# A change to a kernel

A Trainium2 kernel in Tile. Each change is traced through the code before it is run; then its result is given, and at the end why.

## The inputs

From the reference program:

~~~python
D_MODEL = 1024
BATCH = 1
SEQ = 512
DEPTH = 2
N_A_LAYERS = DEPTH // 2
N_B_LAYERS = DEPTH - N_A_LAYERS
HEAD_DIM = 64
MIX_WIDTH = D_MODEL
MEM_HEADS = 4
MEM_WIDTH = MEM_HEADS * HEAD_DIM
MAIN_WIDTH = MIX_WIDTH - MEM_WIDTH
CHUNK = 128
A_GROUPS = 6
A_GROUP_DIM = MAIN_WIDTH // A_GROUPS
FOX_HEADS = MAIN_WIDTH // HEAD_DIM
Q_BLOCK = 128
N_MEM = 256
D_FF = -(-8 * D_MODEL // (3 * 256)) * 256
RMS_EPS = 1e-6
LN_EPS = 1e-5
FORGET_BIAS = 4.0
kernel_name = "yoco_gmlp_fox_memory_hybrid"
_drawn_inputs = setup_inputs
def setup_inputs(seed: int = 0) -> dict:
    key = jax.random.key(seed)
    ks = jax.random.split(key, 24)
    f32 = jnp.float32
    def dense(k, shape, fan_in):
        return jax.random.normal(k, shape, f32) * (fan_in ** -0.5)
    def gain(k, shape):
        return 1.0 + 0.05 * jax.random.normal(k, shape, f32)
    x = jax.random.normal(ks[0], (BATCH, SEQ, D_MODEL), f32)
    mem = jax.random.normal(ks[1], (BATCH, N_MEM, D_MODEL), f32)
    w_shared_kv = jnp.concatenate([
        dense(ks[19], (D_MODEL, 2 * MAIN_WIDTH), D_MODEL),
        0.1 * dense(ks[20], (D_MODEL, FOX_HEADS), D_MODEL)], axis=-1)
    return {
        'x': x,
        'mem': mem,
        'ln_mix_pre': gain(ks[2], (DEPTH, D_MODEL)),
        'ln_mix_post': gain(ks[3], (DEPTH, D_MODEL)),
        'ln_ffn_pre': gain(ks[4], (DEPTH, D_MODEL)),
        'ln_ffn_post': gain(ks[5], (DEPTH, D_MODEL)),
        'ln_mem': gain(ks[6], (DEPTH, D_MODEL)),
        'w_mem_kv': dense(ks[7], (DEPTH, D_MODEL, 2 * MEM_WIDTH), D_MODEL),
        'w_out': dense(ks[8], (DEPTH, MIX_WIDTH, D_MODEL), MIX_WIDTH),
        'w_ffn_gate': dense(ks[9], (DEPTH, D_MODEL, D_FF), D_MODEL),
        'w_ffn_up': dense(ks[10], (DEPTH, D_MODEL, D_FF), D_MODEL),
        'w_ffn_down': dense(ks[11], (DEPTH, D_FF, D_MODEL), D_FF),
        'w_in_a': dense(ks[12], (N_A_LAYERS, D_MODEL, 2 * MAIN_WIDTH + MEM_WIDTH), D_MODEL),
        'w_spatial': dense(ks[13], (N_A_LAYERS, A_GROUPS, CHUNK, CHUNK), CHUNK),
        'b_spatial': 1.0 + 0.05 * jax.random.normal(ks[14], (N_A_LAYERS, A_GROUPS, CHUNK), f32),
        'ln_v_g': gain(ks[15], (N_A_LAYERS, MAIN_WIDTH)),
        'ln_v_b': 0.02 * jax.random.normal(ks[16], (N_A_LAYERS, MAIN_WIDTH), f32),
        'ln_shared': gain(ks[17], (D_MODEL,)),
        'w_shared_kv': w_shared_kv,
        'b_forget': FORGET_BIAS + 0.1 * jax.random.normal(ks[18], (FOX_HEADS,), f32),
        'w_in_b': dense(ks[21], (N_B_LAYERS, D_MODEL, MAIN_WIDTH + MEM_WIDTH), D_MODEL),
    }
def setup_inputs(seed=0):
    import zlib
    import numpy as np
    out = dict(_drawn_inputs(seed))
    spreads = {}
    factors = {'ln_mem': 5.18,
     'ln_v_b': 5.969,
     'b_forget': 28.472,
     'b_spatial': 2.788,
     'ln_v_g': 4.021,
     'ln_shared': 8.0}
    for name, (base, spread) in spreads.items():
        noise = np.random.default_rng([zlib.crc32(name.encode()), seed]).standard_normal(out[name].shape)
        drawn = base * np.exp(spread * noise) if base else spread * noise
        out[name] = jnp.asarray(drawn.astype(out[name].dtype))
    for name, factor in factors.items():
        out[name] = (out[name] * factor).astype(out[name].dtype)
    return out
~~~

## The kernel

This version passes the check below. Parts that the changes do not touch are left out, as marked.

~~~python
from contextlib import ExitStack, contextmanager
from itertools import cycle
import concourse.bass as bass
import concourse.tile as tile
from concourse import mybir
from concourse._compat import with_exitstack
F32 = mybir.dt.float32
F32R = mybir.dt.float32r
BF16 = mybir.dt.bfloat16
AF = mybir.ActivationFunctionType
ALU = mybir.AluOpType
AX = mybir.AxisListType
PSUM = bass.MemoryType.PSUM
P = 128
T = 512
D = 1024
KT = 8
TB = T // P
NMEM = 256
# ... lines 20 to 27 left out
WIDE = 256 + HEADS
# ... lines 29 to 33 left out
def hybrid(ctx: ExitStack, tc: tile.TileContext, i: dict, out: bass.AP):
# ... lines 35 to 38 left out
    tp = ctx.enter_context(tc.tile_pool(name="temps", bufs=4))
    wp = ctx.enter_context(tc.tile_pool(name="weights", bufs=4))
    sp = ctx.enter_context(tc.tile_pool(name="small", bufs=8))
    pp = ctx.enter_context(tc.tile_pool(name="psum", bufs=3, space=PSUM))
    hp = ctx.enter_context(tc.tile_pool(name="rows", bufs=1))
    dp = ctx.enter_context(tc.tile_pool(name="scratch", bufs=1, space=bass.MemoryType.DRAM))
    n_of = {}
    last_load, last_exp, last_split, last_hi, last_turn = ([None] for _ in range(5))
    def name(s):
        n_of[s] = n_of.get(s, 0) + 1
        return f"{s}_{n_of[s]}"
    def act(s, dt=F32R, shape=(P, T)):
        return ap.tile(list(shape), dt, tag="a", name=name(s))
# ... lines 52 to 65 left out
    for _ in range(9):
# ... lines 67 to 96 left out
    def pair_of_parts(n=512, aside=False):
        if aside:
            return act("whi"), act("wlo")
        return tuple(wp.tile([P, 2 * WIDE], F32R, tag=t, name=name("w" + t), bufs=8)[:, :n] for t in ("hi", "lo"))
    def cut(pair, w):
        return [(pair[0][:, d : d + w], pair[1][:, d : d + w]) for d in range(0, pair[0].shape[1], w)]
    def raw_tile():
        return wp.tile([P, 1024], F32, tag="raw", name=name("raw"), bufs=4)
    def loaded(src, raw=None):
        raw = raw_tile() if raw is None else raw
        load(raw, src)
        return raw
    def prepared(src, shape, eng=None):
        raw = wp.tile([P, 1024], F32, tag="raw", name=name("raw"), bufs=4)
        n = shape[0] * shape[1]
        dst = raw[:, :n].rearrange("p (a b) -> p a b", a=src.shape[1]) if len(src.shape) == 3 else raw[:, :n]
        load(dst, src)
        return weight_parts(raw, shape, eng)
    def weight_parts(raw, shape, eng=None):
        n = shape[0] * shape[1]
        parts = []
        for d in range(0, n, 512):
            pair = pair_of_parts(min(512, n - d))
            split(raw[:, d : min(d + 512, n)], *pair, eng)
            parts += cut(pair, shape[1])
        return parts
    two_sums, to_sum, credit, last_pow, last_scale = {}, [], [0, 0], [], []
    def load(dst, src):
        last_load[0] = nc.sync.dma_start(dst, src)
        credit[1] += credit[0]
        if credit[1] >= 1:
            credit[1] -= 1
            sums_ahead()
    def sums_ahead():
        if not to_sum:
            return
        w, layer, m = to_sum.pop(0)
        both = two_sums[w, layer, m] = dp.tile([P, 1040], F32, tag=name("sums"), name=name("sums"))[:, :1024]
        with behind(last_load[0]):
            if w == "w_out":
                four = both.rearrange("p (m k c) -> p m k c", m=4, k=2)
                c = slice(256 * m, 256 * m + 128)
                for dh in range(2):
                    nc.sync.dma_start(four[:, :, dh, :],
                                      i[w][layer, 4 * dh : 4 * dh + 4, :, c].rearrange("m p c -> p m c"))
                more = i[w][layer, 4:8, :, 256 * m : 256 * m + 256].rearrange("m p c -> p m c")
                G.dma_start(both.rearrange("p (m c) -> p m c", m=4), more, accum_op=ALU.add)
            elif w == "w_down":
                four = both.rearrange("p (m k c) -> p m k c", m=4, k=2)
                for dh in range(2):
                    nc.sync.dma_start(four[:, :, dh, :],
                                      i[w][layer, 4 * dh : 4 * dh + 4, :, m, :].rearrange("m p c -> p m c"))
                more = i[w][layer, 4:8, :, m : m + 2, :].rearrange("m p k c -> p m (k c)")
                with behind(*(last_pow if m == 2 else ())):
                    G.dma_start(both.rearrange("p (m c) -> p m c", m=4), more, accum_op=ALU.add)
            else:
# ... lines 153 to 171 stand in the diff
    def token_products(o, x, w, tb, start, stop):
        c = slice(tb * P, (tb + 1) * P)
        mm3(o.rearrange("p (m c) -> p m c", c=P), (x[0][:, c], x[1][:, c]), w, start, stop)
    def mm3(o, w, x, start, stop, more=False):
        PE.matmul(o, w[0], x[0], start=start, stop=False, skip_group_check=more)
        PE.matmul(o, w[0], x[1], start=False, stop=False, skip_group_check=more)
        return PE.matmul(o, w[1], x[0], start=False, stop=stop, skip_group_check=more)
    def group(ws, xs, cols, tags, nk=KT, what="ps", after={}, lag=0):
        c0, c1 = cols
        outs = [ps(t, (P, c1 - c0), s=what) for t in tags]
        def step(b, k):
            return mm3(outs[b], ws[b][k], (xs[k][0][:, c0:c1], xs[k][1][:, c0:c1]), k == 0, k == nk - 1)
        last = len(ws) - 1
        for k in range(nk):
            for b in range(last):
                end = step(b, k)
            for x in range(0 if k == lag else k, k + 1) if k >= lag else ():
                end = step(last, x)
            if k in after:
                with behind(end):
                    after[k]()
        return outs
    def queue(blocks):
        fs, loads = [], {}
        for load, some in blocks:
            loads.setdefault(max(len(fs) - 3, 0), []).append(load)
            fs += some
        def run(n):
            for f in (*loads.get(n, ()), fs[n]):
                f()
        return [lambda n=n: run(n) for n in range(len(fs))]
    def take(pieces, n):
        some = pieces[:n]
        del pieces[:n]
        return some
    @contextmanager
    def behind(*some):
        with ExitStack() as stack:
            for x in some:
                stack.enter_context(tc.issue_after(x.ins))
            yield
    def later(src_dst):
        with tc.issue_after(last_load[0].ins):
            for dst, src in src_dst:
                nc.sync.dma_start(dst, src)
    def split(src, hi, lo, eng=None):
        last_hi[0] = A.copy(hi, src)
        last_split[0] = last_hi[0], (eng or V).tensor_sub(lo, src, hi)
    def scaled_parts(src, g, hi, lo):
        last_hi[0] = A.activation(hi, src, AF.Copy, scale=g)
        return V.scalar_tensor_tensor(out=lo, in0=src, scalar=g, in1=hi, op0=ALU.mult, op1=ALU.subtract)
# ... lines 223 to 227 left out
    class Norm:
# ... lines 229 to 239 left out
        def finish(self, cols):
# ... lines 241 to 244 left out
            for tb in tbs:
                some = self.sums(tb, cols)
# ... lines 247 to 251 left out
        def sums(self, tb, cols):
# ... lines 253 to 260 left out
    class PairNorm(Norm):
# ... lines 262 to 273 left out
        def sums(self, tb, cols):
# ... lines 275 to 279 left out
    def normed_parts(block, k, cols, hi, lo):
        c0, c1 = cols
        return scaled_parts(h[:, k, c0:c1], gain(block, k), hi[:, c0:c1], lo[:, c0:c1])
    def parts(s):
        return [(act(f"{s}hi"), act(f"{s}lo")) for _ in range(KT)]
# ... lines 285 to 287 left out
    def load_mem():
        tiles = [plain("mem", (P, 2, NMEM)) for _ in range(KT // 2)]
        for k2, t in enumerate(tiles):
            nc.sync.dma_start(t, i["mem"][:, 2 * k2 : 2 * k2 + 2, :])
        return tiles
# ... lines 293 to 307 left out
    def mem_inputs(layer, memt):
        xs = []
        for k in range(KT):
            t = act("mparts", shape=(P, 2, NMEM))
            scaled_parts(memt[k // 2][:, k % 2, :], gain(G_MEM + layer, k), t[:, 0, :], t[:, 1, :])
            xs.append((t[:, 0, :], t[:, 1, :]))
        return xs
    def mem_project(layer, xs, wk):
        keys = []
        wv = [prepared(i["w_mem_v"][layer, kh], (4, 256)) for kh in range(2)]
        for m in range(2):
# ... lines 319 to 321 left out
            for j in range(2):
                own, other = rows(j)
                both = act("memk", shape=(P, 2, NMEM))
                A.copy(both[own, 0, :], kf[own, :])
                V.tensor_sub(both[own, 1, :], kf[own, :], both[own, 0, :])
                if layer:
                    G.dma_start(both[other, :, :].bitcast(F32), both[own, :, :].bitcast(F32))
                else:
                    A.copy(both[other, 0, :], kf[own, :])
                    V.tensor_sub(both[other, 1, :], kf[own, :], both[own, 0, :])
                keys.append(both)
        vals = []
        for mt in range(2):
# ... lines 335 to 341 left out
            vals.append(act("memv", shape=(P, MH, 2, 64)))
            split(vf.rearrange("p (a b) -> p a b", a=MH), vals[mt][:, :, 0, :], vals[mt][:, :, 1, :])
        return keys, vals
    def store(src, mixed, m):
        mixed[m] = act("mixedhi"), act("mixedlo")
        split(src, *mixed[m])
    joined = {}
    def join(o, mixed, m, j, whole=None):
        own, _ = rows(j)
# ... lines 351 to 357 left out
        if j:
            return (lambda: whole(m, joined[m])) if whole else lambda: split(joined[m], *mixed[m])
    class Softmax:
# ... lines 361 to 374 left out
        def turn(self, n, pieces):
            tr = ps("tr", s="tr")
            hi, lo = temp("pT", dt=F32R), temp("pT", dt=F32R)
# ... lines 378 to 380 left out
            split(tr[:, :w], hi[:, :w], lo[:, :w])
            last_turn[0] = last_hi[0]
            self.tr[n] = hi, lo
# ... lines 384 to 408 left out
    class FoxHead(Softmax):
# ... lines 410 to 414 left out
        def logits(self, tb):
            qa, qc, ka, kc = self.parts
# ... lines 417 to 447 left out
    def attend(heads, before={}, between={}):
# ... lines 449 to 451 left out
        for n, u in enumerate(list(heads) + [None]):
# ... lines 453 to 456 left out
            for what in steps:
# ... lines 458 to 463 left out
                elif what[0] in "SN":
                    if u:
                        (u.logits if what[0] == "S" else u.norm)(x)
                elif r and x in r.blocks:
                    rest = (r.transpose if what[0] == "T" else r.values)(x)
                    if rest:
                        late.append(rest)
# ... lines 471 to 474 left out
    def mem_heads(layer, q, mixed, whole=None):
        heads = [MemHead(layer, pr, j, q, mixed, whole) for pr in range(2) for j in range(2)]
        return heads
    def layer_a():
        a = parts("a")
        pre = Norm()
        wq, w0 = ([], []), []
        raws = [wp.tile([P, 1024], F32, tag="raw", name=name("raw"), bufs=4) for _ in range(4)]
        def some_weights(raw, src, half, parts, w):
            c = slice(512 * half, 512 * half + 512)
            last_load[0] = nc.sync.dma_start(raw[:, c], src[:, c])
            pair = pair_of_parts()
            split(raw[:, c], *pair)
            parts.extend(cut(pair, w))
        def first_rows():
            pair = pair_of_parts()
            w = raws[2][:, :512]
# ... lines 492 to 496 left out
            for k in range(2):
                hi, lo = (t[:, 256 * k : 256 * k + 256] for t in pair)
                with behind(*ends):
                    V.tensor_copy(hi, w[:, 256 * k : 256 * k + 256])
                    V.tensor_sub(lo, w[:, 256 * k : 256 * k + 256], hi)
                ends = [normed_parts(G_MIX_PRE, k, cols, *a[k]) for cols in ((FULL,) if k else HALVES)]
            w0.extend(cut(pair, 256))
        def query_weights(m, half):
            some_weights(raws[m], i["w_a_q"][m], half, wq[m], P)
        def first_value_weights(n):
            some_weights(raws[2 + n // 2], i["w_a_v"][0, n // 2], n % 2, w0, 256)
# ... lines 508 to 549 left out
        def value_block(j):
            w, o = [], []
            def load():
                for kh in range(2):
                    w.extend(prepared(i["w_a_v"][j, kh], (4, 256)))
            def piece(tk, kh):
                if kh == 0:
                    o.append(ps("mm", (P, 256), s="v"))
# ... lines 558 to 564 left out
            return load, [lambda tk=tk, kh=kh: piece(tk, kh) for tk in range(TB) for kh in range(2)]
        with tc.tile_pool(name="sgu", bufs=1) as lp:
# ... lines 567 to 584 left out
            qf = [plain("q") for _ in range(2)]
# ... lines 586 to 594 left out
            q = [(act("q"), act("q")) for _ in range(2)]
            for f, pair in zip(qf, q):
                stacked(f, FULL, pair)
            mem_kv.append(mem_project(0, xs, wk))
# ... lines 599 to 604 left out
            wsf = wp.tile([P, 1024], F32, tag="raw", name="wsf", bufs=4)
# ... lines 606 to 610 left out
            def spatial_parts():
                for g in range(0, NG, 2):
                    both = wp.tile([P, 2 * WIDE], F32R, tag="hi" if g else "lo", name=name("whi"), bufs=8)[:, :512] \
                        .rearrange("p (a b c) -> p a b c", a=2, b=2)
                    split(wsf[:, g * P : (g + 2) * P].rearrange("p (a c) -> p a c", a=2), both[:, :, 0, :], both[:, :, 1, :])
                    two_ws.append(both)
                    ws.extend(both[:, n] for n in range(2))
            def spatial_bias():
# ... lines 619 to 621 left out
                for n, both in enumerate(two_ws):
                    o = ps("lg", (P, 2, P), s="rows")
                    for part in range(2):
                        PE.matmul(o, tri[:, 384:], both[:, :, part, :], start=part == 0, stop=part == 1)
# ... lines 626 to 635 left out
            def gate_weights(n):
                while len(wu) < min(n, NG):
                    wu.append(prepared(i["w_a_u"][len(wu)], (KT, P)))
            def gate_piece(k):
                if k == 0:
                    gate_weights(1)
                    gate.append(ps("mm"))
                mm3(gate[0], wu[0][k], a[k], k == 0, k == KT - 1)
            def gate_inputs(m):
                gate_weights(m + 2)
                [o] = group([wu[m]], a, FULL, ["lg"]) if m else gate
                us.append(plain("u"))
# ... lines 648 to 650 left out
            to_sum.extend(("w_out", 0, q) for q in range(2))
            pairs = OutPairs(0)
            between[1].append(sums_ahead)
            between[2].append(sums_ahead)
            between[1].append(spatial_parts)
            between[3].append(spatial_bias)
            between[4] = [lambda k=k: gate_piece(k) for k in range(KT)]
            attend(mem_heads(0, q, mixed, pairs.whole), between=between)
# ... lines 659 to 670 left out
            def normed(j):
                for tp2 in range(2):
                    vt = vg[j, tp2]
                    for n in range(2):
                        tk = 2 * tp2 + n
                        if n:
                            A.activation(vt[:, n, :], vt[:, n, :], AF.Identity, bias=nb[:, tk : tk + 1],
                                         scale=rv[:, tk : tk + 1])
                        else:
                            V.tensor_scalar(out=vt[:, n, :], in0=vt[:, n, :], scalar1=mv[:, tk, 0:1],
                                            scalar2=rv[:, tk : tk + 1], op0=ALU.subtract, op1=ALU.mult)
                    hi, lo = act("vhi", shape=(P, 2, 256)), act("vlo", shape=(P, 2, 256))
                    split(vt, hi, lo)
                    vp[j, tp2] = (hi, lo)
            def spatial(g):
                t = temp("s", (P, TB, P))
                c = slice((g % 2) * P, (g % 2 + 1) * P)
                for tp2 in range(2):
                    o = ps("mm", (P, 2, 2, P), s="s")
                    hi, lo = vp[g // 2, tp2]
                    for n in range(2):
                        PE.matmul(o[:, n], hi[:, n, c], ws[g], start=True, stop=False)
                        PE.matmul(o[:, n, 1, :], lo[:, n, c], ws[g][:, 0, :], start=False, stop=True)
                    two = t[:, 2 * tp2 : 2 * tp2 + 2, :]
                    V.scalar_tensor_tensor(out=two, in0=o[:, :, 0, :], scalar=vcols[:, g : g + 1],
                                           in1=bsp[:, g, :].unsqueeze(1).to_broadcast([P, 2, P]),
                                           op0=ALU.mult, op1=ALU.add)
                    V.scalar_tensor_tensor(out=two, in0=o[:, :, 1, :], scalar=vcols[:, g : g + 1], in1=two,
                                           op0=ALU.mult, op1=ALU.add)
                t2 = temp("sgu")
                V.tensor_mul(t2, t.rearrange("p a b -> p (a b)"), us[g])
                if g < 2:
                    pairs.whole(g, t2)
                else:
                    store(t2, mixed, g)
            to_sum.extend(("w_gate", 0, 6 + 2 * j) for j in range(8))
            credit[0] = 0.5
            gate_inputs(0)
            stats()
            gate_inputs(1)
            normed(0)
            gate_inputs(2)
            normed(1)
            normed(2)
# ... lines 715 to 722 stand in the diff
            for g in range(3, NG):
                spatial(g)
                for f in take(more, 5 if g < NG - 1 else 4):
                    f()
        return mix_tail(0, mixed, pairs.ys)
    def tail_of(xs, load, ys, eps=None, last=False, turned_sign=False):
        ws, tail_split = {}, [None]
        nk = len(xs)
        ss, v, r = small("ss", 12), small("v"), small("r")
        def tail(tb, halfway=None, ahead=None):
            if not ws:
                for dh in range(2):
                    for kp in range(nk // 2):
                        ws[kp, dh] = load(kp, dh, dh == 1)
                tail_split[0] = last_split[0]
            c = slice(tb, tb + 1)
            final = last and tb == TB - 1
            two = small("two", 1) if final else None
            with_gain = [temp("yg") for _ in range(2)] if final else None
            at = [(0, 0, 4), (1, 0, 2), (1, 2, 4)] if final else [(0, 0, 4), (1, 0, 4)]
            for n, (dh, m0, m1) in enumerate(at):
                o = ps("lg" if dh and m0 == 0 else "mm", s="y")
                cols = slice(m0 * P, m1 * P)
                for k in range(nk):
                    w = [part[:, m0:m1, :] for part in ws[k // 2, dh][k % 2]]
                    token_products(o[:, cols], xs[k], w, tb, k == 0, k == nk - 1)
                y = ys[tb][dh][:, cols]
                (V.tensor_sub if turned_sign and dh else V.tensor_add)(y, o[:, cols], y)
                junk = temp("sq", (P, T), "sq", 3, BF16)
                one = ss[:, 3 * tb + n : 3 * tb + n + 1]
                if final and n == len(at) - 1:
                    V.tensor_tensor_reduce(out=junk[:, cols], in0=y, in1=y, scale=1.0 / D, scalar=two,
                                           op0=ALU.mult, op1=ALU.add, accum_out=v[:, c])
                    rows = ps("lg", s="rows")
                    for k in range(4):
                        PE.transpose(rows[:, k * P : (k + 1) * P], h[:, k, tb * P : (tb + 1) * P], ident)
                    o = ps("mm", s="idle")
                    for x in range(8):
                        PE.transpose(o[:, x % 4 * P : (x % 4 + 1) * P], ident, ident)
# ... lines 762 to 768 left out
                elif n == len(at) - 1:
# ... lines 770 to 783 left out
                return
            first = ahead() if ahead else ()
            def scale():
                with behind(*first):
                    for y in ys[tb]:
                        A.activation(y, y, AF.Copy, scale=r[:, c])
            if ahead:
                return scale
            scale()
        return tail, ys, tail_split
    def turned(ys, k, tbs, out):
        for n, tb in enumerate(tbs):
            PE.transpose(out[:, n * P : (n + 1) * P], ys[tb][k // 4][:, k % 4 * P : (k % 4 + 1) * P], ident)
    def residual(o, k, cols, post):
        c0, c1 = cols
        V.scalar_tensor_tensor(out=h[:, k, c0:c1], in0=o, scalar=gain(post, k), in1=h[:, k, c0:c1],
                               op0=ALU.mult, op1=ALU.add)
    def out_part(layer, mixed):
        ys = [[None] * 2 for _ in range(TB)]
        def block(dh):
            w, o = [], []
            def load():
                for kp in range(2):
                    w.extend(out_weights(layer, kp, dh))
            def piece(tb, n):
                if n == 0:
                    o.append(ps("mm", s="y"))
                for k in range(2 * n, 2 * n + 2):
                    token_products(o[tb], mixed[ORDER[k]], w[k], tb, k == 0, k == 3)
                if n == 1:
                    ys[tb][dh] = plain("y")
                    A.copy(ys[tb][dh], o[tb])
            return load, [lambda tb=tb, n=n: piece(tb, n) for tb in range(TB) for n in range(2)]
        return ys, [block(dh) for dh in range(2)]
    class OutPairs:
        ORDERED = (0, 2, 3, 1, 6, 5, 4)
        def __init__(self, layer):
            self.layer, self.waiting, self.pairs = layer, {}, []
            self.ys = [[None] * 2 for _ in range(TB)]
# ... lines 823 to 830 stand in the diff
            flat = lambda x: x.rearrange("p a b -> p (a b)")
            t = temp("tsum")
            one = act("mixedhi"), act("mixedlo")
            split(u1, *one)
            V.tensor_sub(t[:, left], u1[:, right], u0[:, right])
            V.tensor_sub(u0[:, right], u0[:, left], u0[:, right])
            V.scalar_tensor_tensor(out=t[:, right], in0=u0[:, right], scalar=-1.0, in1=u1[:, right],
                                   op0=ALU.mult, op1=ALU.subtract)
            zero = act("mixedhi"), act("mixedlo")
            split(u0, *zero)
            V.scalar_tensor_tensor(out=u1[:, left], in0=t[:, right], scalar=-1.0, in1=u1[:, left],
                                   op0=ALU.mult, op1=ALU.subtract)
            both, last = (flat(p()), flat(p())), p()
            split(t, *both)
            split(u1[:, left], last[:, 0], last[:, 1])
            half = lambda pair, c: tuple(x[:, c] for x in pair)
            self.pairs.append({0: half(zero, left), 6: half(zero, right), 2: half(one, left), 5: half(one, right),
                               1: half(both, left), 3: half(both, right), 4: (last[:, 0], last[:, 1])})
# ... lines 849 to 869 stand in the diff
                V.tensor_add(r["a11"], r["a21"], r["a11"])
            elif n == 5:
                V.tensor_add(r["a12"], r["a11"], r["a12"])
            src = r[{0: "a11", 1: "s3", 2: "a12", 3: "a11", 4: "a22", 5: "a12", 6: "a21"}[n]]
            w = pair_of_parts()
            split(src, *(x.rearrange("p (m c) -> p m c", c=P) for x in w))
            return w
        def product(self, n, q, w):
            bank = {0: "x", 3: "x", 6: "x", 5: "x", 2: "z", 1: "y", 4: "y"}[n]
            first = n in (0, 2, 1)
            if first and q == 0:
                self.o[bank] = [ps("tr" if bank == "x" else "lg", s="y") for _ in range(2)]
            for t in range(2):
                x = self.pairs[q][n]
                tokens = slice(t * P, (t + 1) * P)
                mm3(self.o[bank][t], tuple(part[:, tokens] for part in x), w, first and q == 0, False, True)
                if q:
                    self.tap(n, t, self.o[bank][t])
        def tap(self, n, t, o):
            ys = self.ys
            if n in (0, 3, 6):
                kept = self.o[n, t] = act("kept", F32)
                A.copy(kept, o)
            if n == 5:
                ys[2 + t][0] = plain("y")
                A.copy(ys[2 + t][0], o)
            elif n in (2, 4, 6):
                tb, dh = {2: (t, 0), 4: (t, 1), 6: (2 + t, 1)}[n]
                ys[tb][dh] = plain("y")
                V.tensor_add(ys[tb][dh], self.o["y"][t] if n == 6 else o, self.o[{2: 0, 4: 3, 6: 6}[n], t])
        def pieces(self):
            order = [(n, q) for n in self.ORDERED for q in range(2)]
            ready = {}
            def begin():
                for x in range(3):
                    ready[x] = self.weights(*order[x])
            def run(x):
                if x + 3 < len(order):
                    ready[x + 3] = self.weights(*order[x + 3])
                self.product(*order[x], ready.pop(x))
            return begin, [lambda x=x: run(x) for x in range(len(order))]
    def mix_tail(layer, mixed, ys):
# ... lines 912 to 918 stand in the diff
        h0, h1 = HALVES
        xs = {} if scaled is not None else parts("xs")
        def turn(half, pairs):
            cols = HALVES[half]
            c0, c1 = cols
            for j in pairs:
                tr = ps("tr", s="yt")
                for x in range(2):
                    turned(ys, 2 * j + x, (2 * half, 2 * half + 1), tr[:, 256 * x : 256 * x + 256])
                for x in range(2):
                    residual(tr[:, 256 * x : 256 * x + 256], 2 * j + x, cols, post)
                    if scaled is None:
                        normed_parts(pre, 2 * j + x, cols, *xs[2 * j + x])
                if scaled is not None:
                    scaled[j, half] = plain("hs", (P, 2, 256))
                    awaited = half == 0 and j == 3
                    if awaited:
                        xs[j, half] = [act(f"xs{n}", shape=(P, 2, 256)) for n in ("hi", "lo")]
                        for x in range(2):
                            scaled_parts(h[:, 2 * j + x, c0:c1], gain(pre, 2 * j + x),
                                         *(t[:, x, :] for t in xs[j, half]))
                    for x in range(2):
                        to, of, by = scaled[j, half][:, x, :], h[:, 2 * j + x, c0:c1], gain(pre, 2 * j + x)
                        if awaited:
                            V.tensor_scalar_mul(to, of, by)
                        else:
                            A.activation(to, of, AF.Copy, scale=by)
                    if not awaited:
                        xs[j, half] = pair_parts("xs", scaled[j, half])
                nnorm.pair(j, cols)
            return last_hi
        def inputs(half):
            if scaled is not None:
                return [tuple(t[:, k % 2, :] for t in xs[k // 2, half]) for k in range(KT)]
            c0, c1 = HALVES[half]
            return [tuple(t[:, c0:c1] for t in xs[k]) for k in range(KT)]
        for tb in range(3):
            tail(tb)
        turn(0, range(2))
# ... lines 958 to 974 left out
    def pair_parts(s, src, room=None):
        hi, lo = room or [act(f"{s}{n}", shape=(P, 2, 256)) for n in ("hi", "lo")]
        split(src, hi, lo)
        return hi, lo
    def combined(xs, scaled, xp):
        t3, d2, t4 = [], [], []
        for j in range(2):
# ... lines 982 to 984 left out
            t3.append(pair_parts("t3", b12))
            V.scalar_tensor_tensor(out=b22, in0=b11, scalar=-1.0, in1=b22, op0=ALU.mult, op1=ALU.subtract)
            d2.append(pair_parts("d2", b22))
            V.scalar_tensor_tensor(out=b21, in0=b22, scalar=-1.0, in1=b21, op0=ALU.mult, op1=ALU.subtract)
            t4.append(pair_parts("t4", b21, [xp.tile([P, 2, 256], F32R, tag="t4", name=name("t4")) for _ in range(2)]))
        def end():
            for j in range(2):
                split(scaled[j, 0], *xs[j, 1])
        halves = lambda pairs: [tuple(t[:, x, :] for t in p) for p in pairs for x in range(2)]
        quadrant = lambda j, half: halves([xs[j, half], xs[j + 1, half]])
        return (quadrant(0, 0), halves(t3), quadrant(2, 0), halves(d2), halves(t4), quadrant(2, 1), quadrant(0, 1)), end
    class Seven:
        def __init__(self, xs, w, layer, m, tag, rows, room=None, raws=None):
            raws = raws or raw_tile
            self.xs, self.tag, self.rows, self.room = xs, tag, rows, room
            self.parts = {}
            if (w, layer, m) in two_sums:
                both, raw = loaded(two_sums[w, layer, m], raws()), loaded(i[w][layer, m], raws())
                self.s3, self.a21 = both[:, :512], both[:, 512:]
                self.a22 = temp("a22")
                nc.sync.dma_start(self.a22, i[w][layer, m + 1, :, 512:])
                self.summed = True
            else:
                raw, more = loaded(i[w][layer, m], raws()), loaded(i[w][layer, m + 1], raws())
                self.a21, self.a22 = more[:, :512], more[:, 512:]
                self.summed = False
            self.a11, self.a12 = raw[:, :512], raw[:, 512:]
        def form(self, n):
            a11, a12, a21, a22 = self.a11, self.a12, self.a21, self.a22
            if n == 7:
                if not self.summed:
                    self.s3 = temp("s3")
                    with behind(last_split[0][1]):
                        V.tensor_add(self.s3, a11, a21)
                        V.tensor_add(a21, a21, a22)
                return self.s3
            if n == 6:
                V.tensor_add(a11, a21, a11)
            elif n == 3:
                V.tensor_add(a12, a11, a12)
            return {1: a11, 2: a12, 3: a12, 4: a22, 5: a21, 6: a11}[n]
        def product(self, o, x, n, more=False):
            pair = pair_of_parts()
            split(self.form(n), *pair)
            for k, w in enumerate(cut(pair, P)):
                mm3(o, w, self.xs[x][k], k == 0 and not more, k == KT // 2 - 1, more)
        def run(self, n):
# ... lines 1032 to 1038 left out
            elif n == 7:
# ... lines 1040 to 1042 left out
            elif n == 6:
                self.product(self.p, 3, 6, True)
                A.copy(self.s2[:, left], self.p)
            elif n == 4:
                self.product(self.q[:, left], 4, 4, True)
            elif n == 2:
                self.product(self.x, 2, 2, True)
                A.copy(self.s1[:, left], self.x)
            elif n == 5:
# ... lines 1052 to 1059 left out
    class Down:
        def __init__(self, layer, k, u0, u1, t):
            self.layer, self.k, self.u0, self.u1, self.t = layer, k, u0, u1, t
            self.parts = {}
        def form(self, n):
            left, right = (slice(*c) for c in HALVES)
            u, c = {0: (self.u0, left), 1: (self.t, left), 2: (self.u1, left), 3: (self.t, right),
                    4: (self.u1, left), 5: (self.u1, right), 6: (self.u0, right)}[n]
            tag, bufs = ("acc", 2) if n == 2 else ("p", 6)
            both = self.parts[n] = tp.tile([P, 2, 256], F32R, tag=tag, name=name("ff"), bufs=bufs)
            split(u[:, c], both[:, 0], both[:, 1])
        def sums(self):
# ... lines 1072 to 1083 left out
        def weights(self, which, raws=None):
            raws = raws or raw_tile
            four = lambda t: t.rearrange("p (m c) -> p m c", m=4)
            sums = four(two_sums["w_down", self.layer, self.k]) if which else None
            if which == 0:
                self.a12 = four(temp("a12"))
                nc.sync.dma_start(self.a12, self.block(0, 1))
            elif which == 1:
                raw, t = four(raws()), four(temp("t"))
                src = i["w_down"][self.layer, :4, :, self.k : self.k + 2, :].rearrange("m p k c -> p m (k c)")
                last_load[0] = nc.sync.dma_start(raw, src)
                last_load[0] = nc.sync.dma_start(t, sums[:, :, P:])
                self.a11, self.a12, self.a21 = raw[:, :, :P], raw[:, :, P:], t
            else:
                raw = raws()
                self.s3, self.a22 = four(raw[:, :512]), four(raw[:, 512:])
                last_load[0] = nc.sync.dma_start(self.s3, sums[:, :, :P])
                last_load[0] = nc.sync.dma_start(self.a22, self.block(1, 1))
        def product(self, n, o, start, stop):
            if n == 3:
                V.tensor_add(self.a11, self.a21, self.a11)
            elif n == 5:
                V.tensor_add(self.a12, self.a11, self.a12)
            src = {0: "a11", 1: "s3", 2: "a12", 3: "a11", 4: "a22", 5: "a12", 6: "a21"}[n]
            if n not in self.parts:
                self.form(n)
            both = self.parts.pop(n)
            w = pair_of_parts()
            split(getattr(self, src), *(x.rearrange("p (m c) -> p m c", c=P) for x in w))
            for t in range(2):
                tokens = slice(t * P, (t + 1) * P)
                mm3(o[t], (both[:, 0, tokens], both[:, 1, tokens]), w, start, stop, True)
    def feed_forward(layer, phase, xp, meanwhile=None):
# ... lines 1117 to 1120 left out
        def hidden(gate, up, f, cols):
# ... lines 1122 to 1129 left out
            split(ff[:, :n], f[0][:, c0:c1], f[1][:, c0:c1])
        fs = [(act("fhi"), act("flo")) for _ in range(2)]
# ... lines 1132 to 1143 left out
        kept_h = dp.tile([P, KT, T], F32, tag=name("rows"), name=name("rows"))
# ... lines 1145 to 1149 left out
        ys = [[None] * 2 for _ in range(TB)]
        kept_y = dp.tile([TB, 2, P, T], F32, tag=name("plain"), name=name("plain"))
        kept = [ps("tr", s="x") for _ in range(2)]
        for tb, dh in [(t, d) for d in range(2) for t in range(2)] + [(t, d) for t in (2, 3) for d in range(2)]:
# ... lines 1154 to 1165 left out
        def places():
            j = len(downs)
            downs.append(Down(layer, 2 + 2 * j, act("u", F32), plain("u"),
# ... lines 1169 to 1174 left out
        def up_rows(row, u, some):
            if row:
                V.scalar_tensor_tensor(out=u, in0=u, scalar=-1.0, in1=gates[1], op0=ALU.mult, op1=ALU.mult)
                if not some:
                    downs[-1].form(2)
            else:
                V.tensor_mul(u, u, gates[0])
            if some:
                split(u, *some[row])
            elif not row:
                downs[-1].sums()
        def sets(m, some=None):
            sums_ahead()
            yield Seven(xs, "w_gate", layer, m, "mm", gate_rows, raws=more_raws if m == 4 else None)
# ... lines 1189 to 1196 left out
        before = lambda: None
# ... lines 1198 to 1219 left out
        o = {0: [ps("mm", s="p") for _ in range(2)], 3: [ps("lg", s="p") for _ in range(2)]}
        one, two, aside = [], [], []
        def tap(n):
            for t in range(2):
                x, y = o[n][t], ys[t]
                z = ys[2 + t]
                if n == 0:
                    one.append(act("ua", F32))
                    A.copy(one[t], x)
                    y[0] = act("ya", F32)
                    V.tensor_add(y[0], x, aside[t])
                elif n == 3:
                    V.tensor_add(one[t], x, one[t])
                elif n == 6:
                    two.append(act("ub", F32))
                    V.tensor_add(two[t], x, one[t])
                elif n == 5:
                    z[0] = act("yb", F32)
                    V.tensor_add(z[0], x, two[t])
                elif n == 1:
# ... lines 1240 to 1258 left out
        for t in range(2):
            aside.append(temp("aside", tag="acc", bufs=2))
            A.copy(aside[t], kept[t])
        first_pass(1, (5,))
        o[6] = [ps("tr", s="p") for _ in range(2)]
# ... lines 1264 to 1267 left out
        o.update({1: [ps("mm", s="q") for _ in range(2)], 4: [ps("lg", s="q") for _ in range(2)]})
# ... lines 1269 to 1285 left out
        fs = [(act("fhi"), act("flo")) for _ in range(4)]
        before = None
# ... lines 1288 to 1308 left out
        return tail_of(fs, lambda kp, dh, aside: down_weights(layer, 18 + 2 * kp, dh, aside), ys, eps, layer == 1, True)
    def layer_b(phase, fp):
        bnorm = PairNorm()
        r4b = bnorm.r4
        qm = [(act("q"), act("q")) for _ in range(2)]
        qs = [plain("q") for _ in range(6)]
# ... lines 1315 to 1330 left out
        def shared_inputs(k0, k1):
            for k in range(k0, k1):
                s_act.append((act("shi"), act("slo")))
                normed_parts(G_SHARED, k, FULL, *s_act[k])
        def pair_block(src, xs, use):
            w, o = [], []
            def load():
                w.extend(prepared(src, (KT, P)))
            def piece(n):
                if n == 0:
                    o.append(ps("mm", s="qk"))
# ... lines 1342 to 1345 left out
            return load, [lambda n=n: piece(n) for n in range(4)]
        def query_block(m):
            return pair_block(i["w_b_q"][m], a, lambda o: queries(m, o, FULL))
        def key_block(m):
            def use(o):
                keys.append(act("k", F32))
# ... lines 1352 to 1358 left out
        def wide_weights(kh):
            raw = loaded(i["w_v"][0, kh])
            if kh == 0:
                later([(wf, i["w_f"]), (bf, i["b_f"].partition_broadcast(P))])
            parts = []
            for x in range(2):
                hi, lo = (t.rearrange("p (a b) -> p a b", a=2) for t in pair_of_parts(2 * WIDE))
                split(raw[:, 512 * x : 512 * x + 512].rearrange("p (a b) -> p a b", a=2),
                      hi[:, :, :256], lo[:, :, :256])
                k = 4 * kh + 2 * x
                split(wf[:, k : k + 2, :], hi[:, :, 256:], lo[:, :, 256:])
                parts += [(hi[:, n, :], lo[:, n, :]) for n in range(2)]
            return parts
        def value_block(j):
            w, o = [], []
            n = WIDE if j == 0 else 256
            def load():
                for kh in range(2):
                    w.extend(prepared(i["w_v"][j, kh], (4, 256)) if j else wide_weights(kh))
            def piece(tk, kh):
                if kh == 0:
                    o.append(ps("mm", (P, n), s="v"))
# ... lines 1381 to 1390 left out
            return load, [lambda tk=tk, kh=kh: piece(tk, kh) for tk in range(TB) for kh in range(2)]
# ... lines 1392 to 1395 left out
        def logarithms():
# ... lines 1397 to 1407 left out
            gates["parts"] = fsmall("lfh", F32R), fsmall("lfl", F32R)
            split(lf, *gates["parts"])
# ... lines 1410 to 1419 left out
        qcs, kcs = [[act(s) for _ in range(2)] for s in ("qc", "kc")]
# ... lines 1421 to 1423 left out
        def pair_split(pr):
            pair["q"], pair["k"] = pair_of_parts(), pair_of_parts()
            split(qs[pr], *pair["q"])
            split(keys[pr], *pair["k"])
        def head_sums(u, n):
            _, qc, _, kc = u.parts
            G.dma_start(qc[66:68, :].bitcast(F32), cc[n : n + 33 : 32, :].bitcast(F32))
            G.dma_start(kc[64:66, :].bitcast(F32), cc[64 + n : 64 + n + 33 : 32, :].bitcast(F32))
        def head_parts(u, n):
            own, other = rows(u.j)
            qc, kc = qcs[n % 2], kcs[n % 2]
            u.parts = qa, qc, ka, kc = act("qa"), qc, act("ka"), kc
# ... lines 1436 to 1441 left out
        heads, before = [], {}
        for n in range(HEADS):
            pr, j = divmod(n, 2)
            u = FoxHead(pr, j, split_vals[pr % 2], mixed)
            def values(u=u):
                for t2 in range(2):
                    src = vals[u.pr // 2, t2][:, :, (u.pr % 2) * P : (u.pr % 2 + 1) * P]
                    dst = u.vals[:, 2 * t2 : 2 * t2 + 2]
                    split(src.rearrange("p a (b c) -> p a b c", b=2), dst[:, :, :, 0, :], dst[:, :, :, 1, :])
            make = lambda u=u, n=n: head_parts(u, n)
            before[n - 1] = [make] if j else [lambda pr=pr: pair_split(pr), make, values]
            heads.append(u)
# ... lines 1454 to 1458 left out
        for tb in range(TB):
            n = T - tb * P
            for x, part in enumerate(gates["parts"]):
# ... lines 1462 to 1482 left out
    def memory():
        xs = mem_inputs(1, load_mem())
        yield
        mem_kv.append(mem_project(1, xs, mem_key_weights(1)))
        yield
    gain_rows = []
    def end_gains():
# ... lines 1490 to 1493 left out
        for dh in range(2):
            gain_rows.append(plain("gr"))
            nc.sync.dma_start(gain_rows[dh], row[4 * dh : 4 * dh + 4, :].rearrange("m c -> (m c)").partition_broadcast(P))
        yield
    with tc.tile_pool(name="ffn0", bufs=4) as xp:
# ... lines 1499 to 1501 left out
    with tc.tile_pool(name="ffn1", bufs=4) as xp:
        tail, ys, _ = feed_forward(1, phase, xp, end_gains())
# ... lines 1504 to 1528 left out
    for tb in range(TB):
        parts = iter((range(4), range(4, 8)))
        done = lambda: give(tb - 1, next(parts))
        tail(tb, done if tb == TB - 1 else None)
        for some in parts if tb else ():
# ... lines 1534 to 1541 left out
def kernel(**inputs):
# ... lines 1543 to 1553 left out
    arrays = {
# ... lines 1555 to 1562 left out
        "w_out": stack(lambda w: flat(_blocks(w)[:, :, ORDER]), x["w_out"]),
# ... lines 1564 to 1586 left out
~~~

## The check

Each version is built for the chip and then run in the instruction-level simulator with its race detector on. The run must end, and the outputs must be finite and agree with the reference within bounds. A version can fail by a data race, a semaphore race, a deadlock, NaN or inf, wrong values, a read of memory that it has not written, or a refusal by the build. The simulator fills memory that was never written with NaN and refuses most reads of bytes that still belong to an earlier tile. Tile gives a tile its slot at its first write; tiles of one tag take their slots in the order in which the code first writes them, while other ready work may be reordered; a deadlock over slots is found when the kernel is built. The race detector takes semaphore waits and drains, with what follows from them, as order. Queue order serves between TensorE's matmuls and transposes, except in the row-tile case below; on another engine it does not order a compute instruction's write after an earlier compute instruction's read, whatever the distance. It also counts as data races, when nothing orders them, two engines on one PSUM bank and 32-partition quadrant, reads included; two matmuls from different row tiles of one tiling mode into one bank and quadrant; and two Pool instructions in which different Q7 cores both read or both write the same 16 partitions, the cores being counted from each operand's start partition. A wait on an engine's compute instruction covers its earlier compute instructions. Most reads of SBUF or PSUM bytes last written under another tensor's name are refused, padding included.

## Change 1, to the kernel above

~~~diff
--- before.py
+++ after.py
@@ -153,19 +153,28 @@
                 nc.sync.dma_start(both.rearrange("p (a c) -> p a c", a=2),
                                   i[w][layer, m : m + 2, :, :512].rearrange("a p c -> p a c"))
                 G.dma_start(both, i[w][layer, m + 1], accum_op=ALU.add)
-    def moving_pair(src, aside=False):
+    def moving_pair(src, aside=False, apart=False):
+        parts = []
+        if apart:
+            raws = [act("raw", F32).rearrange("p (m c) -> p m c", m=4) for _ in range(2)]
+            for x in range(2):
+                load(raws[x], src[:, :, x * P : x * P + P])
+            for raw in raws:
+                hi, lo = (t.rearrange("p (m c) -> p m c", m=4) for t in pair_of_parts(aside=aside))
+                split(raw, hi, lo)
+                parts.append((hi, lo))
+            return parts
         raw = wp.tile([P, 1024], F32, tag="raw", name=name("raw"), bufs=4)
         load(raw.rearrange("p (m c) -> p m c", m=4), src)
         four = raw.rearrange("p (m k c) -> p m k c", m=4, k=2)
-        parts = []
         for x in range(2):
             hi, lo = (t.rearrange("p (m c) -> p m c", m=4) for t in pair_of_parts(aside=aside))
             split(four[:, :, x, :], hi, lo)
             parts.append((hi, lo))
         return parts
-    def out_weights(layer, kp, dh, aside=False):
+    def out_weights(layer, kp, dh, aside=False, apart=False):
         return moving_pair(i["w_out"][layer, 4 * dh : 4 * dh + 4, :, 256 * kp : 256 * kp + 256]
-                           .rearrange("m p c -> p m c"), aside)
+                           .rearrange("m p c -> p m c"), aside, apart)
     def down_weights(layer, k, dh, aside=False):
         return moving_pair(i["w_down"][layer, 4 * dh : 4 * dh + 4, :, k : k + 2, :]
                            .rearrange("m p k c -> p m (k c)"), aside)
@@ -715,8 +724,11 @@
             for m in range(3, NG):
                 if m == 4:
                     pairs.load_first()
+                    pairs.forms(6)
                 spatial(m - 3)
                 gate_inputs(m)
+                if m == 4:
+                    pairs.forms(0)
             pairs.load_more()
             begin, more = pairs.pieces()
             begin()
@@ -823,8 +835,8 @@
             self.raws, self.o = {}, {}
         def whole(self, m, f):
             self.waiting[m] = f
-            if m % 2:
-                self.form(self.waiting[m - 1], f)
+        def forms(self, m):
+            self.form(self.waiting[m], self.waiting[m + 1])
         def form(self, u0, u1):
             left, right = (slice(*c) for c in HALVES)
             p = lambda: tp.tile([P, 2, 256], F32R, tag="p", name=name("ff"), bufs=6)
@@ -849,21 +861,17 @@
         def load_first(self):
             four = lambda t: t.rearrange("p (m c) -> p m c", m=4)
             for q in range(2):
-                raw = raw_tile()
+                raw, both = raw_tile(), raw_tile()
                 load(four(raw), i["w_out"][self.layer, :4, :, 256 * q : 256 * q + 256].rearrange("m p c -> p m c"))
-                self.raws[q] = {"a11": four(raw)[:, :, :P], "a12": four(raw)[:, :, P:]}
+                load(both, two_sums["w_out", self.layer, q])
+                self.raws[q] = {"a11": four(raw)[:, :, :P], "a12": four(raw)[:, :, P:],
+                                "s3": four(both)[:, :, :P], "a21": four(both)[:, :, P:]}
         def load_more(self):
-            four = lambda t: t.rearrange("p (m c) -> p m c", m=4)
-            tiles = {}
-            for x in ("a21", "s3", "a22"):
-                for q in range(2):
-                    tiles[x, q] = four(act(x, F32))
-                    sums = four(two_sums["w_out", self.layer, q])
-                    src = {"s3": sums[:, :, :P], "a21": sums[:, :, P:],
-                           "a22": i["w_out"][self.layer, 4:8, :, 256 * q + P : 256 * q + 256]
-                           .rearrange("m p c -> p m c")}[x]
-                    last_load[0] = nc.sync.dma_start(tiles[x, q], src)
-                    self.raws[q][x] = tiles[x, q]
+            for q in range(2):
+                self.raws[q]["a22"] = act("a22", F32).rearrange("p (m c) -> p m c", m=4)
+                last_load[0] = nc.sync.dma_start(
+                    self.raws[q]["a22"],
+                    i["w_out"][self.layer, 4:8, :, 256 * q + P : 256 * q + 256].rearrange("m p c -> p m c"))
         def weights(self, n, q):
             r = self.raws[q]
             if n == 3:
@@ -912,7 +920,7 @@
         attended = last_exp[0]
         def load(kp, dh, aside):
             with behind(attended):
-                return out_weights(layer, 2 + kp, dh, aside)
+                return out_weights(layer, 2 + kp, dh, aside, layer == 0)
         return tail_of([mixed[k] for k in ORDER[4:]], load, ys, turned_sign=layer == 0)
     def boundary(phase, post, pre, nnorm, dst, block, evac, scaled=None):
         tail, ys, tail_split = phase
~~~

### Trace

**Step 1. The hunks, in order.**
- `moving_pair` gains `apart`. It takes two `act("raw", F32)` tiles (tag "a") with a load each, in place of one `wp` "raw" tile. The pair tiles are unchanged.
- `out_weights` passes `apart` through.
- In the `m` loop, at `m == 4`, `pairs.forms(6)` is added after `load_first()`, and `pairs.forms(0)` after `gate_inputs(4)`.
- `whole` now only stores `f`. The new `forms(m)` calls `form(waiting[m], waiting[m + 1])`, which uses tags "a" and "p" and a temp.
- `load_first` takes two `raw_tile()` per `q`, so four in all (tag "raw", `bufs=4`). The second is filled from `two_sums["w_out", layer, q]`.
- `load_more` now loads only `a22`, into two "a" tiles instead of six.
- The layer-0 tail calls `out_weights` with `apart` true.

**Step 2. `apart`: shapes and writers.**
The source in `out_weights` is `[p, m=4, c=256]`. `src[:, :, x * P : x * P + P]` gives columns 0..127 for x=0 and 128..255 for x=1, each `[128, 4, 128]`. `act("raw", F32)` is `[128, 512]`, viewed as `(m c)` with m=4, which matches.
The old view `four[:, :, x, :]` had k = x over the same 128 columns, so the values agree. `load(raws[x], ...)` writes each tile whole before `split(raw, hi, lo)` reads it. Two loads instead of one call the `credit` code twice, so `sums_ahead` may run earlier. That only pops `to_sum` sooner, which is harmless to values here.
The operands are fp32 SBUF on A and V, which is legal. The "a" pool's slot count is in a left-out line, so its room cannot be formed. `load_more` gives back four "a" tiles before this point.

**Step 3. `forms` and the keys of `waiting`.**
Question: are `waiting[6]` and `waiting[7]` set before `forms(6)`? The memory heads were given `pairs.whole`, and `join` returns `lambda: whole(m, joined[m])`. `attend` runs before the loop, so those entries exist. The value of `m` for memory pairs is in left-out lines. ORDER and `"mixed[k] for k in ORDER[4:]"` are too, so 6 and 7 rest on the call itself.
`spatial(0)` at m=3 and `spatial(1)` at m=4 call `pairs.whole(0, t2)` and `pairs.whole(1, t2)`. `forms(0)` comes after `spatial(1)`, so both keys exist.
`pairs` is appended in the order (6,7), then (0,1). Under the old odd-m trigger it was filled in the same order, because the memory pair came first. The index `q` therefore keeps its meaning.
`t2 = temp("sgu")` for g=0 and g=1 stays live until `forms(0)`. No `temp` beyond those of `gate_inputs(4)` is printed between them. The default temp tag is unseen. This is not the decisive place.

**Step 4. `load_first`: contents.**
`four(both)` views `[128, 1024]` as `[p, 4, 256]`. In `sums_ahead` for "w_out", the DRAM tile is `(m k c)` with m=4 and k=2. Its first 128 columns per m get the sum of both `dh` parts, and `G.dma_start(..., accum_op=ALU.add)` then adds the second row blocks. Old `load_more` took `s3` from `sums[:, :, :P]` and `a21` from `sums[:, :, P:]`. The new slices are the same columns, so the meaning is kept.
`two_sums["w_out", 0, q]` is set by the two `sums_ahead` calls in `between[1]` and `between[2]`, before the loop. The DRAM read-after-write order comes from Tile's dependencies. The contents close correctly.

**Step 5. `load_first`: slots of tag "raw".**
`raw_tile()` and `prepared` both write `wp.tile([P, 1024], F32, tag="raw", ..., bufs=4)`, so there are four slots in all. The next question is which raw tiles are asked for after `load_first`.

`gate_inputs(m)` calls `gate_weights(m + 2)`, and `gate_weights(n)` prepares until `len(wu)` is `min(n, 6)`. By hand:
- `gate_piece(0)`: `wu` reaches 1.
- `gate_inputs(0)`: 2. `gate_inputs(1)`: 3. `gate_inputs(2)`: 4.
- m=3: `gate_weights(5)`, so 5.
- m=4: `load_first` takes raws R0, B0, R1, B1, then `spatial(1)`, then `gate_inputs(4)` with `gate_weights(6)`. This prepares `wu[5]` into a raw tile W5.
- m=5: `gate_weights(7)` is clipped to 6, so nothing.

W5 is the fifth "raw" tile, first written after R0, B0, R1, B1 in code order. Before the change, `load_first` held only R0 and R1, which left two slots for W5.

**Step 6. When are the four released?**
The readers of R0, B0, R1, B1 are in `weights(n, q)`, which is reached from `begin()` and `run(x)` after the loop. The order is n = 0, 2, 3, 1, 6, 5, 4.
- R0: `a11` and `a12` are read at n=0, 2, 3 and 5, and the last read is the split at n=5, q=0.
- B0: `s3` at n=1, and `a21` at n=3 and n=6. The read at n=6, q=0 is the last on the printed lines, unless lines left out between n=3 and n=5 read it again, which would only be later.
- R1 and B1: the same with q=1.

So the earliest release is after the split for n=6, q=0, the ninth entry of `order`. Every slot is held until then, so W5 cannot be written before it.

**Step 7. Can that split run without W5?**
`weights` does `w = pair_of_parts()` and then `split(src, ...)`. `pair_of_parts` takes tags "hi" and "lo" of `wp` with `bufs=8`. `weight_parts` for `wu[5]` takes two pairs of the same tags: n = 8·128 = 1024, so d = 0 and 512. Those are written by `split(raw[:, d : ...], *pair)`, which reads W5.

In code order the two hi/lo pairs of `wu[5]` come before every pair of `pairs.weights`. Tiles of one tag are first written in code order, so the pair of `weights(0, 0)` cannot be written until W5's splits have run.

The cycle is:
- W5's load waits for a release among R0, B0, R1, B1.
- The release waits for splits into "hi"/"lo".
- Those splits come behind `wu[5]`'s pairs.
- Those pairs wait for W5's load.

Reordering other ready work does not break it, since tiles of one tag are first written in code order, in "raw" as in "hi" and "lo". A left-out line that grew `wu` to 6 earlier would break it, but the two printed callers are the only ones seen. An early growth would also make `gate_inputs`'s own `gate_weights(m + 2)` idle. Finding: a slot deadlock at build.

**Step 8. `load_more` and the rest.**
`a22` is an "a" tile `[128, 512]` viewed `[p, 4, 128]`, filled from the same DRAM columns as before and read by n=4. `V.tensor_add(r["a11"], r["a21"], r["a11"])` now has both inputs in "raw" tiles starting at partition 0, so both are in one quadrant. The Trainium skill warns of two SBUF inputs that start in different quadrants, and that does not arise here.

**Step 9. Weighing.**
The data movement agrees with the old version in columns and values. The new hold of all four "raw" slots ahead of `wu[5]`'s load forms a cycle through the "raw" and "hi"/"lo" tags. It holds on every schedule that keeps the first-write order, and it is met at build, ahead of any numeric check. Room in the "a" pool is a lesser doubt. The forecast is a deadlock over slots.

Verdict before the run: it deadlocks (chance of passing: 6 in 100).

### Result

The version deadlocked.

~~~text
DeadlockException: Deadlock detected!
Tile room_1_2613 (needed by I-2875, InstDMACopy from kernel.py::125) is waiting for a slot of tag 'h' of pool 'rows' (bufs=1); all of that tag's slots are held by h_1_118.
Tile raw_22_1479 (needed by I-1480, InstDMACopy from kernel.py::125) is waiting for a slot of tag 'raw' of pool 'weights' (bufs=4); all of that tag's slots are held by raw_18_1428, raw_19_1429, raw_20_1435, raw_21_1436.
If the tiles on a line above must be live at the same time, raise bufs= for their tag or give some of them another tag.
  line 1590, in kernel: with tile.TileContext(nc) as tc:
~~~

## Trying a fix

Step 7 found this cycle. In the second line, raw_18 to raw_21 are load_first's four tiles in the four "raw" slots, and raw_22, needed by I-1480, is wu[5]'s. The room_1 wait on h_1 is likely downstream. A repair must prepare wu[5] before load_first.

~~~diff
--- before.py
+++ after.py
@@ -724,4 +724,5 @@
             for m in range(3, NG):
                 if m == 4:
+                    gate_weights(NG)
                     pairs.load_first()
                     pairs.forms(6)
~~~

The raw tile of wu[5] is now written before load_first's four, and its splits need only "hi" and "lo" slots that earlier gate groups release. At m == 4, wu[3], wu[4], wu[5] and the spatial weights fill at most eight "hi" slots. gate_inputs(4) then prepares nothing. The load order against sums_ahead shifts slightly. The main risk is a second deadlock in the unseen "a" pool, from the tail's apart tiles. Chance of passing: 76 in 100.

The patched version passed the check.

The run confirms the cause for the build and the simulator, not on a chip: the stall is gone, the room_1 wait with it, and the feared shortage in the "a" pool did not come. The patch cures the fault for the check and keeps every part of the change; it gives up the earlier place of `load_first`'s loads ahead of `wu[5]`'s. "A repair must prepare wu[5] before load_first" is too strong: taking fewer "raw" tiles in `load_first`, as before the change, would also break this wait.

## Why change 1 failed

The rule that decides the case is the stated Tile rule: tiles of one tag are first written in code order and share its `bufs` slots. Before the change `load_first` took two "raw" tiles and left two slots for `wu[5]`, whose own splits release the slot again.

On a chip. The build stops while the instructions are being ordered, so no program exists and nothing reaches a chip.

The trace in hindsight. The verdict before the run, a slot deadlock at build, was right. Steps 5 to 7 decided it: the "hi"/"lo" order, which the message does not name, follows from the code and the first-write rule. Step 5's counts of `wu` (5 at m=3, 6 at m=4) and step 6's place of n=6, q=0 as ninth in `order` hold on recount.

Step 3 is false in "No `temp` beyond those of `gate_inputs(4)`": between `t2` of g=0 and `forms(0)` stand also `temp("s", ...)` and `temp("sgu")` in `spatial(1)`, and `temp("tsum")` in the `form` that `forms(6)` calls. Step 6's "lines left out between n=3 and n=5" do not exist; `weights` is printed whole. Step 3 also counts "mixed[k] for k in ORDER[4:]" among the left-out lines, but it is printed in the last hunk of the diff; only the value of `ORDER` is left out.

Step 4 is false in "Its first 128 columns per m get the sum of both `dh` parts": the loop over `dh` copies the two parts side by side into `four[:, :, dh, :]`, and only the accumulating DMA adds, which makes the first half a11 + a21 and the second a21 + a22. Its conclusion, that the new slices are the same columns as the old ones, holds.

Steps 2 and 3 rested on left-out lines (room of tag "a", keys 6 and 7); the patched version keeps both edits and passed, which settles them for the check.

To carry over. When a change makes a prefetch take every slot of a tag and hold them past a loop, check whether the code asks for another tile of that tag before the holders' last readers, and whether those readers must wait for that tile, through its data or, as here, because they write a second tag behind that tile's own outputs.
